# A change to a kernel

A Trainium2 kernel in Tile. Each change is traced through the code before it is run; then its result is given, and at the end why.

## The inputs

From the reference program:

~~~python
D_MODEL = 1024
BATCH = 1
SEQ = 512
DEPTH = 2
GRID_W = 64
CTX_LEN = 256
HEAD_DIM = 64
ROPE_THETA = 10000.0
Q_BLOCK = 128
EPS = 1e-6
B_WIDTH = D_MODEL // 4
B_GROUPS = 4
B_GROUP_DIM = B_WIDTH // B_GROUPS
POOL_WINDOWS = (2, 4, 8, 16)
A_WIDTH = D_MODEL - B_WIDTH
A_Q_HEADS = A_WIDTH // HEAD_DIM
A_KV_HEADS = A_Q_HEADS // 3
A_GROUP = A_Q_HEADS // A_KV_HEADS
A_KV_WIDTH = A_KV_HEADS * HEAD_DIM
A_IN_WIDTH = A_WIDTH + 2 * A_KV_WIDTH + B_WIDTH
D_CH = D_MODEL // 4
C_QK_DIM = HEAD_DIM
C_V_DIM = 2 * HEAD_DIM
C_WIDTH = D_MODEL - D_CH
C_HEADS = C_WIDTH // C_V_DIM
CONV_WIDTH = 31
C_IN_WIDTH = 3 * C_WIDTH + 2 * D_CH
FFN_HIDDEN = -(-8 * D_MODEL // (3 * 256)) * 256
ALPHA = (2.0 * DEPTH) ** 0.25
BETA = (8.0 * DEPTH) ** -0.25
F32 = jnp.float32
RET_HEADS = 4
RET_HEAD_DIM = D_MODEL // 2 // RET_HEADS
RET_VALUE_DIM = D_MODEL // 2 // RET_HEADS
RET_CHUNK = 128
RET_WIDTH = RET_HEADS * RET_VALUE_DIM
WIN_Q_HEADS = 8
WIN_KV_HEADS = 2
WINDOW = 128
N_GROUPS = 4
def setup_inputs(seed=0):
    out = dict(first_inputs(seed))
    for name, value in second_inputs(seed + 1).items():
        if name != "x":
            out[name + "_2"] = value
    return out
def setup_inputs(seed=0):
    import zlib
    import numpy as np
    out = dict(_drawn_inputs(seed))
    spreads = {}
    factors = {'ctx': 2.786,
     'ab_q_gain': 8.0,
     'ab_k_gain': 8.0,
     'ab_pool_scale': 7.62,
     'cd_lambda_q1': 3.876,
     'cd_lambda_k1': 8.0,
     'cd_lambda_q2': 8.0,
     'cd_lambda_k2': 8.0,
     'cd_subln_gain': 6.868,
     'cd_conv_b': 8.0,
     'cd_conv_ln_g': 8.0,
     'cd_conv_ln_b': 25.54,
     'ada_b': 3.278,
     'ret_gn_gain_2': 7.971,
     'sink_logit_2': 21.692,
     'router_coarse_b_2': 20.701,
     'router_fine_b_2': 7.745}
    for name, (base, spread) in spreads.items():
        noise = np.random.default_rng([zlib.crc32(name.encode()), seed]).standard_normal(out[name].shape)
        drawn = base * np.exp(spread * noise) if base else spread * noise
        out[name] = jnp.asarray(drawn.astype(out[name].dtype))
    for name, factor in factors.items():
        out[name] = (out[name] * factor).astype(out[name].dtype)
    return out
~~~

## The kernel

This version passes the check below. Parts that the changes do not touch are left out, as marked.

~~~python
import math
from contextlib import ExitStack
import numpy as np
import concourse.bass as bass
import concourse.tile as tile
from concourse import mybir
from concourse.bass import ds
from concourse._compat import with_exitstack
F32 = mybir.dt.float32
F32R = mybir.dt.float32r
BF16 = mybir.dt.bfloat16
I32 = mybir.dt.int32
AF = mybir.ActivationFunctionType
ALU = mybir.AluOpType
AX = mybir.AxisListType
PSUM = bass.MemoryType.PSUM
P = 128
D = 1024
KB = D // P
N_LAT, N_CTX = 512, 256
N_ALL = N_LAT + N_CTX
ALPHA = (2.0 * 2) ** 0.25
# ... lines 23 to 62 left out
        for n, t0, tiles in ((N_CTX, 0, 2), (N_LAT, 2, 4)):
# ... lines 64 to 93 left out
    def at(self, part, k, c0, n, nk=1):
# ... lines 95 to 102 left out
class Kern:
    PAGES, PAIRS = 29, 4
    def __init__(self, ctx, tc, I, out, dbg):
        self.ctx, self.tc, self.nc, self.I, self.out, self.dbg = ctx, tc, tc.nc, I, out, dbg or {}
        e = ctx.enter_context
        self.per = e(tc.tile_pool(reuse_waits="tile", name="per", bufs=1))
        self.rawp = e(tc.tile_pool(reuse_waits="tile", name="rawp", bufs=4))
        self.small = e(tc.tile_pool(reuse_waits="tile", name="small", bufs=4))
        self.half = e(tc.tile_pool(reuse_waits="tile", name="half", bufs=3))
        self.ring = e(tc.tile_pool(reuse_waits="tile", name="ring", bufs=self.PAIRS))
        self.arena = e(tc.tile_pool(reuse_waits="tile", name="arena", bufs=self.PAGES))
        self.ps = e(tc.tile_pool(reuse_waits="tile", name="ps", bufs=4, space=PSUM))
    def pt(self, name, shape, dt=F32):
        return self.per.tile(shape, dt, name=name, tag=name, bufs=1)
    def sm(self, shape, name, dt=F32, bufs=4):
        return self.small.tile(shape, dt, name=name, tag=name, bufs=bufs)
    def pg(self, shape, dt, name):
        return self.arena.tile(shape, dt, name=name, tag="pg")
    def hp(self, shape, name, dt=F32, ring="ha"):
        return self.half.tile(shape, dt, name=name, tag=ring, bufs=2 if ring == "ha" else 3)
    def rg(self, shape, dt, name, r):
        return self.ring.tile(shape, dt, name=name, tag=f"r{r}")
    def b1(self, name="b1"):
        return self.ps.tile([P, 512], F32, name=name, tag="b1", bufs=4)
    def b2(self, name="b2"):
        return self.ps.tile([P, 1024], F32, name=name, tag="b2", bufs=2)
    def raw(self, src, a, b, eng=None):
        t = self.rawp.tile([P, 2048], F32, name="raw", tag="raw")
        v = t[:, :a * b].rearrange("p (a b) -> p a b", a=a)
        (eng or self.nc.sync).dma_start(v, src)
        return v
    def bc_row(self, row_ap, n, name, scale=None):
# ... lines 135 to 147 left out
    def split(self, src, shape, name="w"):
        nc = self.nc
        hi, lo = self.rg(shape, F32R, name + "h", 0), self.rg(shape, F32R, name + "l", 1)
        nc.scalar.activation(hi, src, AF.Copy)
        nc.vector.tensor_sub(lo, src, hi.bitcast(F32))
        return hi, lo
# ... lines 154 to 158 left out
    def mm3(self, out, ah, al, bh, bl, start, stop):
        mm = self.nc.tensor.matmul
        mm(out, ah, bh, start=start, stop=False)
        mm(out, ah, bl, start=False, stop=False)
        mm(out, al, bh, start=False, stop=stop)
    def evac_hilo(self, hi, lo, ps, scale=None):
# ... lines 165 to 171 left out
    def put_cat(self, cat, k0, nk, c0, ps, scale=None):
# ... lines 173 to 181 left out
        nc, I = self.nc, self.I
# ... lines 183 to 187 left out
        self.ident = self.sq[:, 0, :]
# ... lines 189 to 192 left out
        ps = self.b1()
# ... lines 194 to 199 left out
        nc, I = self.nc, self.I
# ... lines 201 to 213 left out
        ps = self.b1()
# ... lines 215 to 229 left out
        nc, I = self.nc, self.I
# ... lines 231 to 257 left out
    def mod_cols(self, l, which, lc, lnkey, name):
# ... lines 259 to 266 left out
        else:
            lg = self.col(lnkey[0], lnkey[2]).rearrange("p (q j) -> p q j", q=2)
# ... lines 269 to 293 left out
        nc.scalar.activation(z, x, AF.Identity, bias=sd[:, 2:3], scale=sd[:, 1:2])
# ... lines 295 to 329 left out
    def proj_tile(self, parts, X, t0, n, name="pj"):
        ps = self.b1(name)
# ... lines 332 to 356 left out
    def ffn(self, l, X, tiles, first, x, g2, pre, tail):
        nc, I = self.nc, self.I
# ... lines 359 to 365 left out
        def gemm1(pr):
# ... lines 367 to 369 left out
            chunks = first if pr == 0 else ([(0, N_CTX)] if has_ctx else []) + [(N_CTX, N_LAT)]
            W = {}
            for c0, n in chunks:
                for j in range(2):
                    if j not in W:
                        W[j] = (self.split(rg[:, :, j * P:(j + 1) * P], [P, KB, P]),
                                self.split(ra[:, :, j * P:(j + 1) * P], [P, KB, P]))
                    if c0 >= N_CTX and H[1][j] is None:
                        H[1][j] = self.pg([P, 2, 512], F32R, "hl")
                    ps = self.b2("ag")
                    for o, (wh, wl) in ((512, W[j][0]), (0, W[j][1])):
                        for k in range(KB):
                            self.mm3(ps[:, o:o + n], wh[:, k, :], wl[:, k, :], X.at(0, k, c0, n), X.at(1, k, c0, n),
                                     k == 0, k == KB - 1)
# ... lines 384 to 387 left out
                    nc.scalar.activation(hh, sg[:, :n], AF.Copy)
                    nc.vector.tensor_sub(hpart(H, j, 1, c0, n), sg[:, :n], hh.bitcast(F32))
            return H
        def gemm2(pr, H, tail):
            rw = self.raw(w_out[pr * 256:(pr + 1) * 256, :].rearrange("(j p) f -> p j f", p=P), 2, D)
            wp = [self.split(rw[:, j, :].rearrange("p (a f) -> p a f", a=2), [P, 2, 512]) for j in range(2)]
            if pr == npair - 1:
                pre()
            for t in tiles:
                for o in range(2):
                    ps = self.b1("y")
                    for j in range(2):
                        self.mm3(ps, hpart(H, j, 0, t * P, P), hpart(H, j, 1, t * P, P), wp[j][0][:, o, :], wp[j][1][:, o, :],
# ... lines 401 to 416 left out
    def rope_pair(self, x, C, S, m, w):
        nc = self.nc
        g, h = x.shape[1], x.shape[2]
# ... lines 420 to 423 left out
        for a in range(m):
            for s in range(2):
                nc.gpsimd.tensor_mul(ov[:, :, :, a, s, :], xv[:, :, :, a, 1 - s, :],
                                     sv[:, :, a, s, :].unsqueeze(2).to_broadcast([P, g, h, w]))
        nc.vector.tensor_mul(t1, x, C.unsqueeze(2).to_broadcast([P, g, h, 2 * m * w]))
        nc.vector.tensor_add(x, t1, t2)
    def rms_heads(self, x, d, eng=None):
        nc = self.nc
        g = x.shape[1]
# ... lines 433 to 437 left out
        ss = self.sm([P, 2, 16], "ss")
        nc.vector.reduce_sum(ss[:, 0, :g], sq, axis=AX.X)
        nc.scalar.activation(ss[:, 0, :g], ss[:, 0, :g], AF.Sqrt, bias=self.eps[:, 0:1], scale=1.0 / d)
        nc.vector.reciprocal(ss[:, 1, :g], ss[:, 0, :g])
        nc.vector.tensor_mul(x, x, ss[:, 1, :g].unsqueeze(2).to_broadcast([P, g, d]))
    def flip(self, dst, srcs, eng):
        nc = self.nc
        ps = self.b1("fl")
        n = len(srcs) * P
        for j, s in enumerate(srcs):
            nc.tensor.transpose(ps[:, j * P:(j + 1) * P], s.bitcast(F32), self.ident)
        if eng == 0:
            nc.scalar.activation(dst, ps[:, :n], AF.Copy)
        else:
            nc.vector.tensor_copy(dst, ps[:, :n])
    def flip_rows(self, pr, s_n, PT, c0):
        nc = self.nc
        for a in range(0, s_n, 4):
            b = min(s_n, a + 4)
            tp = self.b1("pt")
            for s in range(a, b):
                nc.tensor.transpose(tp[:, (s - a) * P:(s - a + 1) * P], pr[:, s * P:(s + 1) * P], self.ident)
            src = tp[:, :(b - a) * P].rearrange("p (s q) -> p s q", q=P)
            if a == 0:
                nc.scalar.activation(PT[:, a:b, c0:c0 + P], src, AF.Copy)
            else:
                nc.vector.tensor_copy(PT[:, a:b, c0:c0 + P], src)
    def soft_exp(self, ps, n, scale):
        nc = self.nc
        nm = self.sm([P, 4], "nm")
        nc.vector.tensor_reduce(nm[:, 0:1], ps[:, :n], axis=AX.X, op=ALU.max, negate=True)
        if scale != 1.0:
            nc.vector.tensor_scalar(nm[:, 1:2], nm[:, 0:1], scale, None, op0=ALU.mult)
        b = nm[:, 1:2] if scale != 1.0 else nm[:, 0:1]
        pr = self.rg([P, 768], F32, "pr", 0)
        nc.scalar.activation(pr[:, :n], ps[:, :n], AF.Exp, bias=b, scale=scale, accum_out=nm[:, 2:3])
        nc.vector.reciprocal(nm[:, 3:4], nm[:, 2:3])
        return pr, nm
    def x_load(self, ts, src):
        self.x = {t: self.pg([P, D], F32, f"x{t}") for t in ts}
# ... lines 478 to 483 left out
        I = self.I
        return I["ctx"][0, t * P:(t + 1) * P, :] if t < 2 else I["x"][0, (t - 2) * P:(t - 1) * P, :]
    def start0(self):
        nc, tc = self.nc, self.tc
        steps = self.ada_start(0)
        x0 = [self.pg([P, D], F32, "x0") for t in range(6)]
        for t in range(6):
            nc.scalar.dma_start(x0[t], self.x_src(t))
        lat = [self.pg([P, 2, 512], F32, "xr") for _ in range(4)]
        cx = [self.pg([P, 4, 256], F32, "xr") for _ in range(2)]
        for t in range(6):
            for h in range(2):
                ps = self.b1("tr")
                for j in range(4):
                    k = 4 * h + j
                    nc.tensor.transpose(ps[:, j * P:(j + 1) * P], x0[t][:, k * P:(k + 1) * P], self.ident)
                if t < 2:
                    nc.scalar.activation(cx[h][:, :, t * P:(t + 1) * P], ps.rearrange("p (k f) -> p k f", k=4), AF.Copy)
                else:
                    for i in range(2):
                        nc.scalar.activation(lat[2 * h + i][:, :, (t - 2) * P:(t - 1) * P],
                                             ps[:, 256 * i:256 * i + 256].rearrange("p (k f) -> p k f", k=2), AF.Copy)
        for s in steps[:8]:
            s()
        GB = [self.mod_cols(0, 0, lc, None, f"m0{lc}") for lc in range(2)]
        X = XT(self)
        for lc in (1, 0):
            G, B = GB[lc]
            c0, n = (0, 256) if lc else (256, 512)
            for k in range(KB):
                v = cx[k // 4][:, k % 4, :] if lc else lat[k // 2][:, k % 2, :]
                h = X.at(0, k, c0, n)
                nc.scalar.activation(h, v, AF.Identity, bias=B[:, k:k + 1], scale=G[:, k:k + 1])
                nc.vector.tensor_scalar(v, v, G[:, k:k + 1], B[:, k:k + 1], op0=ALU.mult, op1=ALU.add)
                nc.vector.tensor_sub(X.at(1, k, c0, n), v, h.bitcast(F32))
        return X, steps[8:]
    def layer0(self, X, extra):
        nc, I = self.nc, self.I
        extra = list(extra)
        RL = [self.pg([P, 4, 4, 64], F32, "RL") for _ in range(4)]
# ... lines 524 to 530 stand in the diff
        nc.gpsimd.tensor_scalar(gq, gq, 0.125, None, op0=ALU.mult)
        tab = self.pg([P, 2, 2, 4, 64], F32, "tab")
        for i, g in enumerate((gq, gk)):
            nc.gpsimd.tensor_mul(tab[:, i, 0], rope[:, :, 0:64], g.unsqueeze(1).to_broadcast([P, 4, 64]))
            for a in range(2):
                for s in range(2):
                    o = 32 * a + 16 * s
                    q = 32 * a + 16 * (1 - s)
                    nc.gpsimd.tensor_mul(tab[:, i, 1, :, o:o + 16], rope[:, :, 64 + o:80 + o],
                                         g[:, q:q + 16].unsqueeze(1).to_broadcast([P, 4, 16]))
        vu = [self.pg([P, 2, 512], F32, "vu") for _ in range(3)]
        def norm_rot(o):
            r = RC[o]
            self.rms_heads(r.rearrange("p t h d -> p (t h) d"), 64)
            for h0, nh, g in ((0, 8, gq),) if o == 0 else ((0, 4, gq), (4, 4, gk)):
                nc.vector.tensor_mul(r[:, :, h0:h0 + nh, :], r[:, :, h0:h0 + nh, :],
                                     g.unsqueeze(1).unsqueeze(1).to_broadcast([P, 2, nh, 64]))
# ... lines 548 to 550 left out
        def sink(o):
            def f(t, ps):
                if o == 2:
                    nc.scalar.activation(vu[t // 2][:, t % 2, :], ps, AF.Copy)
                    return
                if t < 2:
                    nc.scalar.activation(RC[o][:, t], ps.rearrange("p (h d) -> p h d", d=64), AF.Copy)
                    return
                for i in range(2):
                    nc.scalar.activation(RL[2 * o + i][:, t - 2], ps[:, 256 * i:256 * i + 256].rearrange("p (h d) -> p h d", d=64), AF.Copy)
# ... lines 561 to 574 left out
        for t0, nt in ((0, 2), (2, 4)):
# ... lines 576 to 580 left out
            for b in range(2):
                ps = self.b1("pool")
# ... lines 583 to 591 left out
                nc.scalar.activation(pl[:, :n], ps[:, :n], AF.Copy)
                ps = self.b1("mix")
                nc.tensor.matmul(ps[:, :n], wpool[:, b, :], pl[:, :n], start=True, stop=True)
                self.evac_hilo(cat.at(0, 6 + b, t0 * P, n), cat.at(1, 6 + b, t0 * P, n), ps[:, :n], scale=self.vs[:, b:b + 1])
        def halves(h):
            return (slice(0, 2), RC[h // 8][:, :, h % 8, :]), (slice(2, 6), RL[h // 4][:, :, h % 4, :])
        def flip_k(kv):
            kT = []
            ks = [self.rg([P, 6, 2, 64], F32R, "ks", 1) for _ in range(2)]
            for ts, r in halves(12 + kv):
                rk = r.unsqueeze(2).to_broadcast([P, ts.stop - ts.start, 2, 64])
                nc.scalar.activation(ks[0][:, ts], rk, AF.Copy)
# ... lines 604 to 610 left out
        def flip_q(h):
            qs = self.rg([P, 6, 2, 64], F32R, "qs", 1)
            for ts, r in halves(h):
                nc.scalar.activation(qs[:, ts, 0, :], r, AF.Copy)
# ... lines 615 to 619 left out
        def weigh(hp, t):
            n = (2 if t < 2 else 6) * P
            out = []
            for h in (2 * hp, 2 * hp + 1):
                ps = self.b2("sc")
# ... lines 625 to 633 left out
        def attend(hp, t, rows):
# ... lines 635 to 639 left out
            ps = self.b1("o")
# ... lines 641 to 649 left out
        for hp in range(6):
            for t in range(6):
                rows = weigh(hp, t)
                for _ in range(min(2, len(extra))):
                    extra.pop(0)()
# ... lines 655 to 663 left out
        while extra:
            extra.pop(0)()
# ... lines 666 to 671 left out
    def residual(self, tiles, gain, bias):
        gb, bb = self.bc_row(gain, D, "lng", ALPHA), self.bc_row(bias, D, "lnb", ALPHA)
        for t in tiles:
            self.affine(self.nc.gpsimd, self.x[t], self.x[t], gb, bb)
    def first(self):
        nc, I = self.nc, self.I
        X, steps = self.start0()
        tiles = range(6)
# ... lines 680 to 682 left out
        for t in tiles:
            nc.gpsimd.tensor_scalar(x[t], x[t], ALPHA, None, op0=ALU.mult)
        g1 = [self.bc_row(self.mrow[0][c:c + 1, 2 * D:3 * D], D, "g1") for c in range(2)]
        GB = [self.mod_cols(0, 1, c, ("ln1_g", "ln1_b", 0), f"m1{c}") for c in range(2)]
        X = XT(self)
# ... lines 688 to 694 left out
        def pre():
# ... lines 696 to 704 left out
        self.ffn(0, X, tiles, ((0, N_CTX), (N_CTX, N_LAT)), x, [g2[c] for c in lc], pre, tail)
# ... lines 706 to 711 left out
        X = XT(self)
# ... lines 713 to 728 left out
    def layer1(self, X):
        nc, I = self.nc, self.I
# ... lines 731 to 740 left out
        def put_heads(dst, t, ps, scale=1.0):
# ... lines 742 to 789 left out
        def s_u(t, ps):
# ... lines 791 to 793 left out
            tp = self.b1("zt")
# ... lines 795 to 879 left out
        nc, I = self.nc, self.I
# ... lines 881 to 928 left out
    def decay(self):
        nc, I = self.nc, self.I
        a = I["ret_decay_logit_2"]
        x = self.sm([P, 8], "dlx", bufs=1)
        nc.gpsimd.dma_start(x, bass.AP(tensor=a.tensor, offset=a.offset, ap=[[0, P], [1, 8]]))
# ... lines 934 to 936 left out
        nc.scalar.activation(y, w, AF.Exp, scale=-1.0)
# ... lines 938 to 947 left out
        lg = self.sm([P, 8], "dlg", bufs=1)
# ... lines 949 to 962 left out
    def even(self, X):
        nc, I = self.nc, self.I
# ... lines 965 to 976 left out
        sl = I["sink_logit_2"]
        nc.gpsimd.dma_start(sink, bass.AP(tensor=sl.tensor, offset=sl.offset, ap=[[0, P], [1, 8]]))
# ... lines 979 to 982 left out
        def s_qb(t, ps):
            for i in range(2):
                nc.scalar.activation(QB[i][:, t - 2], ps[:, 256 * i:256 * i + 256].rearrange("p (h d) -> p h d", d=64), AF.Copy,
                                     scale=0.125)
                if t == 5:
                    self.rope_pair(QB[i], rope[1][:, :, 0:64], rope[1][:, :, 64:128], 1, 32)
        def s_a(dst, scale):
            def f(t, ps):
# ... lines 991 to 995 left out
                tp = self.b1("tr")
# ... lines 997 to 1032 left out
        def window(t, qT, kT):
# ... lines 1034 to 1038 left out
            for h in range(8):
# ... lines 1040 to 1043 left out
                ps = self.b1("ws")
# ... lines 1045 to 1052 left out
                nc.vector.reduce_max(nm[:, 0, h:h + 1], ps[:, :n], axis=AX.X)
# ... lines 1054 to 1060 left out
            for pair in range(4):
                PT = self.pg([P, 2, 3, P], F32, "wPT")
                for i in range(2):
                    h = 2 * pair + i
                    nc.vector.tensor_scalar(prs[h], prs[h], nm[:, 4, h:h + 1], None, op0=ALU.mult)
                    tp = self.b1("wt")
                    for s in range(nb):
                        nc.tensor.transpose(tp[:, s * P:(s + 1) * P], prs[h][:, s * P:(s + 1) * P], self.ident)
                    if i:
                        nc.vector.tensor_copy(PT[:, i, :nb, :], tp[:, :n].rearrange("p (s q) -> p s q", q=P))
                    else:
                        nc.scalar.activation(PT[:, i, :nb, :], tp[:, :n].rearrange("p (s q) -> p s q", q=P), AF.Copy)
                ps = self.b1("wo")
# ... lines 1074 to 1081 left out
        kaT = [self.pg([P, 2, 512], F32, "kaT") for _ in range(2)]
# ... lines 1083 to 1090 left out
        va = [self.pg([P, 2, 512], F32, "va") for _ in range(2)]
        self.proj(w_in, 1024, 512, X, lat, s_v)
        gng = self.bc_row(I["ret_gn_gain_2"][0:1], 512, "gng")
        ga = [self.pg([P, 2, 512], F32, "ga") for _ in range(2)]
        self.proj(w_in, 1536, 512, X, lat, s_g)
        Y = [self.pg([P, 2, 4, P], F32, "Y") for _ in range(2)]
        for h in range(4):
            AT = [self.pg([P, 2, 512], F32, "AT") for _ in range(2)]
            for jb in range(4):
                ps = self.b1("rs")
                nc.tensor.matmul(ps, kaT[h // 2][:, h % 2, jb * P:(jb + 1) * P], qaT[h // 2][:, h % 2, :], start=True, stop=True)
                nc.vector.tensor_mul(AT[jb // 2][:, jb % 2, :], ps, E[h][:, 384 - P * jb:896 - P * jb])
            ps = self.b1("ry")
# ... lines 1104 to 1107 left out
            mv = self.sm([P, 4, 2], "gmv")
            for t in range(4):
                st = self.sm([P, 6], "gst")
                nc.vector.bn_stats(st, ps[:, t * P:(t + 1) * P])
                nc.vector.bn_aggr(mv[:, t, :], st)
            sd = self.sm([P, 2, 4], "gsd")
# ... lines 1114 to 1118 left out
        for t in range(4):
            y = Y[t // 2][:, t % 2]
            nc.vector.tensor_mul(y, y, ga[t // 2][:, t % 2, :].rearrange("p (h d) -> p h d", d=P))
            tp = self.b1("yt")
            for h in range(4):
                nc.tensor.transpose(tp[:, h * P:(h + 1) * P], y[:, h, :], self.ident)
            self.put_cat(cat, 0, 4, N_CTX + t * P, tp.rearrange("p (h d) -> p h d", d=P))
        return cat
    def dft_consts(self):
        I = self.I
        u = self.raw(I["c_dft_s"].rearrange("(k p) f -> p k f", p=P), 4, 512)
        s = [self.split_pg(u[:, 2 * i:2 * i + 2, :], [P, 2, 512], "dft") for i in range(2)]
        u = self.raw(I["c_dft_d"].rearrange("(k p) f -> p k f", p=P), 2, 512)
        return s, self.split_pg(u, [P, 2, 512], "dft")
    def fourier(self, xs, consts):
        nc = self.nc
        cs_, (dh, dl) = consts
        G, B = self.col("ln2_gain_2", 0), self.sm([P, 2, KB], "dc", bufs=1)
        nc.vector.tensor_scalar(B[:, 0], self.col("ln2_bias_2", 0), math.sqrt(512.0), None, op0=ALU.mult)
        X = XT(self)
        for g in range(4):
            ah, al = self.pg([P, 2, 512], F32R, "ah"), self.pg([P, 2, 512], F32R, "al")
            for b in range(2):
                f0 = (2 * g + b) * P
                ps = self.b1("f1")
                for t in range(4):
                    sh, sl = cs_[t // 2]
                    self.mm3(ps, xs[t][0][:, f0:f0 + P], xs[t][1][:, f0:f0 + P], sh[:, t % 2, :], sl[:, t % 2, :], t == 0, t == 3)
# ... lines 1147 to 1149 left out
                nc.vector.tensor_scalar(v, ps[:, 0:1], G[:, k:k + 1], B[:, 0, k:k + 1], op0=ALU.mult, op1=ALU.add)
                nc.scalar.activation(h0, v, AF.Copy)
                nc.vector.tensor_sub(al[:, b, 0:1], v, h0.bitcast(F32))
            for b in range(2):
                k = 2 * g + b
                cs, sn = slice(b * P, (b + 1) * P), slice(256 + b * P, 256 + (b + 1) * P)
                pq = self.b2("f2")
                for j in range(2):
                    self.mm3(pq[:, 0:258], dh[:, j, cs], dl[:, j, cs], ah[:, j, 0:258], al[:, j, 0:258], j == 0, j == 1)
                for j in range(2):
                    self.mm3(pq[:, 512:768], dh[:, j, sn], dl[:, j, sn], ah[:, j, 256:512], al[:, j, 256:512], j == 0, j == 1)
                q = self.hp([P, 256], "fq")
                nc.scalar.activation(q, pq[:, 512:768], AF.Copy)
# ... lines 1163 to 1167 left out
                nc.scalar.activation(h, y, AF.Copy)
                nc.gpsimd.tensor_sub(X.at(1, k, N_CTX, N_LAT), y, h.bitcast(F32))
        return X
    def moe_consts(self):
        nc = self.nc
        def io(name, shape, pattern, base, cm, dt=F32):
            t = self.pt(name, shape, dt)
            nc.gpsimd.iota(t, pattern=pattern, base=base, channel_multiplier=cm, allow_small_or_imprecise_dtypes=True)
# ... lines 1176 to 1179 left out
        self.pidx = io("pidx", [P, 1], [[0, 1]], 0, 1)
        self.tm = io("tm", [P, 4, 32], [[1, 4], [0, 32]], -32, 0)
        self.trib = self.pt("trib", [P, 2, P], BF16)
        nc.vector.tensor_copy(self.trib[:, 0, :], self.sq[:, 1, :])
        nc.vector.memset(self.trib[:, 1, :], 1.0)
    def mix_out(self, l, w, cat):
        I, x, nc = self.I, self.x, self.nc
        self.xTf = [self.pg([P, 2, 512], F32, "xTf") for _ in range(4)]
        self.xg = self.tc.dram_tile([N_LAT, D], F32, name=f"xg{l}")
        G, B = self.col("ln1_gain_2", l), self.col("ln1_bias_2", l)
        gb = self.bc_row(I["ln1_gain_2"][l:l + 1], D, "lng")
        bb = self.bc_row(I["ln1_bias_2"][l:l + 1], D, "lnb")
        wr = self.pg([P, KB + 1, 36], F32, "wr")
        nc.scalar.dma_start(wr[:, 0:KB, 0:4], I["router_coarse_w_2"][l].rearrange("(k p) e -> p k e", p=P))
        nc.scalar.dma_start(wr[:, 0:KB, 4:36], I["router_fine_w_2"][l].rearrange("(k p) e -> p k e", p=P))
        for nm, c0, n in (("router_coarse_b_2", 0, 4), ("router_fine_b_2", 4, 32)):
            a = I[nm][l:l + 1]
# ... lines 1197 to 1202 stand in the diff
                ps = self.b1("tr")
                for j in range(4):
                    nc.tensor.transpose(ps[:, j * P:(j + 1) * P], z[:, (4 * h + j) * P:(4 * h + j + 1) * P], self.ident)
                for j in range(4):
                    k = 4 * h + j
                    dst, src = self.xTf[k // 2][:, k % 2, (t - 2) * P:(t - 1) * P], ps[:, j * P:(j + 1) * P]
                    if h:
# ... lines 1210 to 1231 stand in the diff
        def sc(i, n):
            return scr[:, i, :4 * n].rearrange("p (t e) -> p t e", t=4)
        L, FM, oh0, oh1, M, T2 = (sc(i, 36 if i == 0 else 32) for i in range(6))
        C, F = L[:, :, 0:4], L[:, :, 4:36]
        def b4(a, n):
            return a.unsqueeze(2).to_broadcast([P, 4, n])
        def first_max(oh, src, m, n, w):
            nc.vector.reduce_max(m, src, axis=AX.X)
            nc.vector.tensor_tensor(oh, src, b4(m, n), op=ALU.is_equal)
            nc.vector.tensor_mul(oh, oh, w.unsqueeze(1).to_broadcast([P, 4, n]))
            v = self.sm([P, 4], "fm")
            nc.vector.reduce_max(v, oh, axis=AX.X)
            nc.vector.tensor_tensor(oh, oh, b4(v, n), op=ALU.is_equal)
        ohg, cm, ec = tl([P, 4, 4], "ohg"), tl([P, 4], "cm"), tl([P, 4, 4], "ec")
        first_max(ohg, C, cm, 4, self.wt[:, 0:4])
        pen = tl([P, 4, 4], "pen")
        nc.vector.tensor_scalar(pen, ohg, -1.0, 1.0e30, op0=ALU.add, op1=ALU.mult)
        F4, M4 = F.rearrange("p t (g e) -> p t g e", g=4), FM.rearrange("p t (g e) -> p t g e", g=4)
        nc.vector.tensor_tensor(M4, F4, ohg.unsqueeze(3).to_broadcast([P, 4, 4, 8]), op=ALU.mult)
        nc.vector.tensor_tensor(M4, M4, pen.unsqueeze(3).to_broadcast([P, 4, 4, 8]), op=ALU.add)
        m1, m2 = tl([P, 4], "m1"), tl([P, 4], "m2")
        first_max(oh0, FM, m1, 32, self.wt)
        nc.vector.scalar_tensor_tensor(FM, oh0, -3.0e30, FM, op0=ALU.mult, op1=ALU.add)
        first_max(oh1, FM, m2, 32, self.wt)
        nc.vector.tensor_add(M, oh0, oh1)
        Mb = tl([P, 4, 32], "Mb", BF16)
        nc.vector.tensor_copy(Mb, M)
        ps = self.b1("cnt")
        for t in range(4):
            for u in range(t + 1):
                nc.tensor.matmul(ps[:, t * 32:(t + 1) * 32], self.trib[:, 0 if u == t else 1, :], Mb[:, u, :],
                                 start=(u == 0), stop=(u == t))
        for t in range(4):
            nc.tensor.matmul(ps[:, 128:160], self.trib[:, 1, :], Mb[:, t, :], start=(t == 0), stop=(t == 3))
        nc.vector.scalar_tensor_tensor(T2.rearrange("p t e -> p (t e)"), ps[:, 0:128], 1.0, M.rearrange("p t e -> p (t e)"),
                                       op0=ALU.add, op1=ALU.mult)
        nc.vector.tensor_scalar(self.posm, T2, -1.0, None, op0=ALU.add)
# ... lines 1269 to 1277 stand in the diff
        nc.vector.reduce_sum(pg, ec, axis=AX.X)
        nc.vector.reciprocal(pg, pg)
        g = tl([P, 4, 4], "g")
        nc.vector.tensor_sub(g[:, 0], m2, m1)
        nc.scalar.activation(g[:, 1], g[:, 0], AF.Exp)
        nc.vector.tensor_scalar(g[:, 0], g[:, 1], 1.0, None, op0=ALU.add)
        nc.vector.reciprocal(g[:, 0], g[:, 0])
        nc.vector.tensor_mul(g[:, 2], g[:, 0], pg)
        nc.vector.tensor_mul(g[:, 3], g[:, 1], g[:, 2])
        nc.vector.tensor_mul(oh0, oh0, b4(g[:, 2], 32))
# ... lines 1288 to 1297 stand in the diff
            return self.small.tile(shape, dt, name=name, tag=name, bufs=1)
        va = tl([P, 3, 32], "va")
        for i in range(3):
            nc.vector.tensor_scalar(va[:, i, :], cnt, float(P * (i + 1)), None, op0=ALU.is_gt)
        no = tl([P, 1], "no")
        nc.vector.reduce_sum(no, va, axis=AX.XY)
        nc.vector.tensor_mul(va, va, self.cand)
        top, e8, c8, t8 = tl([P, 8], "top"), tl([P, 8], "e8"), tl([P, 8], "c8"), tl([P, 8], "t8")
        nc.vector.max(top, va.rearrange("p a b -> p (a b)"))
        nc.vector.tensor_scalar(e8, top, -1.0, 1000.0, op0=ALU.mult, op1=ALU.add)
        nc.vector.tensor_scalar(c8, e8, 32.0, None, op0=ALU.is_ge)
        nc.vector.tensor_scalar(t8, e8, 64.0, None, op0=ALU.is_ge)
        nc.vector.tensor_add(c8, c8, t8)
        nc.vector.scalar_tensor_tensor(e8, c8, -32.0, e8, op0=ALU.mult, op1=ALU.add)
# ... lines 1312 to 1318 stand in the diff
            pe, inf = self.posm[:, :, e:e + 1], self.info[:, :, e, :]
# ... lines 1320 to 1362 stand in the diff
        h = self.hp([P, 4, P], "h", ring="hb")
        sg = self.hp([P, 512], "sg")
        nc.scalar.activation(sg, pgu[:, 0:512], AF.Silu)
        nc.vector.tensor_mul(h.rearrange("p k f -> p f k"), sg.rearrange("p (f k) -> p f k", k=4),
                             pgu[:, 512:1024].rearrange("p (f k) -> p f k", k=4))
        tp = self.b1("ht")
        for j in range(4):
            nc.tensor.transpose(tp[:, j * P:(j + 1) * P], h[:, j, :], self.ident)
        hl = self.pg([P, 2, 4, P], F32R, "htl")
        self.evac_hilo(hl[:, 0], hl[:, 1], tp.rearrange("p (j s) -> p j s", j=4))
# ... lines 1373 to 1381 stand in the diff
                for o in range(2):
# ... lines 1383 to 1390 stand in the diff
        x = self.x
# ... lines 1392 to 1403 stand in the diff
            ev = nc.values_load(self.tabi[0:1, 0, ds(i, 1)], min_val=0, max_val=31,
                                skip_runtime_bounds_check_because="an entry of the list of valid chunks")
            off = self.sm([P, 1], "off", bufs=1)
            nc.vector.tensor_copy(off, self.tabf[:, ds(i, 1)])
            slot = self.slots(ev, XE[2], off)
            self.expert_down(l, yb, ev, slot, self.expert_up(l, ev, slot))
        sc, hid = [], {}
        for e in range(N_EXP + 1):
# ... lines 1412 to 1418 stand in the diff
                    tc.declare_no_dep(s.ins, o.ins, reason="each slot has a row of its own")
                sc.append(s)
            if e == N_EXP - 3:
                late()
        ys = {}
        for t in range(4):
            ys[t] = [self.pg([P, D], F32, "ys") for _ in range(2)]
            for k in range(2):
                (nc.sync if k else nc.scalar).dma_start(ys[t][k], yb[k * N_LAT + t * P:k * N_LAT + (t + 1) * P, :])
        for t in range(4):
            xt = x[t + 2]
            for k in range(2):
                self.wide(lambda e, c: e.tensor_add(xt[:, c], xt[:, c], ys[t][k][:, c]))
            done(t, self.ln_z(xt, 1))
    def wide(self, op):
        op(self.nc.vector, slice(0, 704))
        op(self.nc.gpsimd, slice(704, D))
    def second(self, X):
        nc, I = self.nc, self.I
# ... lines 1438 to 1443 left out
        def done0(t, z):
            xs[t] = self.split_pg(z, [P, D], "fx")
            x[t + 2] = z
        self.moe(0, lambda: st.update(dft=self.dft_consts()), done0)
        X = self.fourier(xs, st["dft"])
# ... lines 1449 to 1451 left out
        def rows():
            st["g"] = self.bc_row(I["ln2_gain_2"][1:2], D, "lng")
            st["b"] = self.bc_row(I["ln2_bias_2"][1:2], D, "lnb")
# ... lines 1455 to 1459 left out
def whole(k):
    k.consts()
    k.second(k.first())
# ... lines 1463 to 1465 left out
_OUT = ((1, N_LAT, D), "float32")
_NAMES = [
# ... lines 1468 to 1472 left out
    "router_coarse_b_2", "router_fine_w_2", "router_fine_b_2", "expert_w_gate_2", "expert_w_up_2", "expert_w_down_2",
]
def kernel(**inputs):
# ... lines 1476 to 1481 left out
    for name, a in given.items():
        arrays[f"in_{name}_dram"] = a
        aps[name] = nc.dram_tensor(f"in_{name}_dram", a.shape, mybir.dt.from_np(a.dtype), kind="ExternalInput").ap()
# ... lines 1485 to 1488 left out
~~~

## The check

Each version is built for the chip and then run in the instruction-level simulator with its race detector on. The run must end, and the outputs must be finite and agree with the reference within bounds. A version can fail by a data race, a semaphore race, a deadlock, NaN or inf, wrong values, a read of memory that it has not written, or a refusal by the build. The simulator fills memory that was never written with NaN and refuses most reads of bytes that still belong to an earlier tile. Tile gives a tile its slot at its first write; tiles of one tag take their slots in the order in which the code first writes them, while other ready work may be reordered; a deadlock over slots is found when the kernel is built.

## Change 1, to the kernel above

~~~diff
--- before.py
+++ after.py
@@ -524,7 +524,8 @@
         RC = [self.pg([P, 2, 8, 64], F32, "RC") for _ in range(2)]
         rope = self.pg([P, 4, 128], F32, "rope")
         nc.gpsimd.dma_start(rope, I["c_rope"][:, :, 0:128])
-        gq, gk = self.sm([P, 64], "gq", bufs=1), self.sm([P, 64], "gk", bufs=1)
+        gqk = self.pg([P, 2, 64], F32, "gqk")
+        gq, gk = gqk[:, 0, :], gqk[:, 1, :]
         for g, nm in ((gq, "ab_q_gain"), (gk, "ab_k_gain")):
             a = I[nm]
             nc.gpsimd.dma_start(g, bass.AP(tensor=a.tensor, offset=a.offset, ap=[[0, P], [1, 64]]))
@@ -1197,6 +1198,12 @@
             nc.scalar.dma_start(wr[:, KB, c0:c0 + n], bass.AP(tensor=a.tensor, offset=a.offset, ap=[[0, P], [1, n]]))
         self.scr = self.pg([P, 7, 144], F32, "scr")
         logits = self.scr[:, 0, :].rearrange("p (t e) -> p t e", t=4)
+        def logit(t):
+            ps = self.b2("lg")
+            for k in range(KB):
+                nc.tensor.matmul(ps[:, 0:36], self.xTf[k // 2][:, k % 2, (t - 2) * P:(t - 1) * P], wr[:, k, :],
+                                 start=(k == 0), stop=(k == KB - 1))
+            nc.vector.tensor_add(logits[:, t - 2, :], ps[:, 0:36], wr[:, KB, :])
         def after(t):
             z = self.ln_z(x[t], 1)
             for h in range(2):
@@ -1210,22 +1217,18 @@
                         nc.scalar.activation(dst, src, AF.Identity, bias=B[:, k:k + 1], scale=G[:, k:k + 1])
                     else:
                         nc.vector.tensor_scalar(dst, src, G[:, k:k + 1], B[:, k:k + 1], op0=ALU.mult, op1=ALU.add)
-            ps = self.b2("lg")
-            for k in range(KB):
-                nc.tensor.matmul(ps[:, 0:36], self.xTf[k // 2][:, k % 2, (t - 2) * P:(t - 1) * P], wr[:, k, :],
-                                 start=(k == 0), stop=(k == KB - 1))
-            nc.vector.tensor_add(logits[:, t - 2, :], ps[:, 0:36], wr[:, KB, :])
+            if t > 2:
+                logit(t - 1)
             self.affine(nc.vector if t == 5 else nc.gpsimd, x[t], z, gb, bb)
-            xp = self.pg([P, KB, P], F32, "xp")
-            nc.scalar.activation(xp, x[t].rearrange("p (f k) -> p k f", k=KB), AF.Copy)
-            nc.scalar.dma_start(self.xg[(t - 2) * P:(t - 1) * P, :], xp.rearrange("p k f -> p (k f)"))
+            nc.sync.dma_start(self.xg[(t - 2) * P:(t - 1) * P, :], x[t])
         self.out_proj(w, cat, range(2, 6), x, None, after)
+        logit(5)
     def route(self, l):
         nc, I = self.nc, self.I
         def tl(shape, name, dt=F32):
             return self.small.tile(shape, dt, name=name, tag=name, bufs=1)
         self.posm = tl([P, 4, 32], "posm")
-        self.info = tl([P, 4, 32, 6], "info", BF16)
+        self.info, self.gates = tl([P, 4, 32, 3], "info", BF16), tl([P, 4, 32, 3], "gates", BF16)
         self.tabf = tl([P, 8], "tabf")
         self.tabi = tl([1, 2, 8], "tabi", I32)
         scr = self.scr
@@ -1269,9 +1272,18 @@
         cnt = tl([P, 32], "cntb")
         nc.vector.tensor_copy(cnt, ps[:, 128:160])
         nc.vector.tensor_mul(T2, M, self.tm)
-        nc.vector.tensor_copy(self.info[:, :, :, 5], T2)
+        nc.vector.tensor_copy(self.info[:, :, :, 2], T2)
         nc.vector.scalar_tensor_tensor(self.info[:, :, :, 0], oh1, 4.0, T2, op0=ALU.mult, op1=ALU.add)
         nc.vector.tensor_scalar(self.info[:, :, :, 1], M, self.pidx, None, op0=ALU.mult)
+        self.gate_src = C, cm, ec, m1, m2, oh0, oh1
+        return cnt
+    def gate_parts(self):
+        nc = self.nc
+        C, cm, ec, m1, m2, oh0, oh1 = self.gate_src
+        def tl(shape, name):
+            return self.small.tile(shape, F32, name=name, tag=name, bufs=1)
+        def b4(a, n):
+            return a.unsqueeze(2).to_broadcast([P, 4, n])
         nc.vector.tensor_tensor(ec, C, b4(cm, 4), op=ALU.subtract)
         nc.scalar.activation(ec, ec, AF.Exp)
         pg = tl([P, 4], "pg")
@@ -1288,10 +1300,9 @@
         nc.vector.tensor_mul(oh1, oh1, b4(g[:, 3], 32))
         nc.vector.tensor_add(oh0, oh0, oh1)
         for i in range(3):
-            nc.vector.tensor_copy(self.info[:, :, :, 2 + i], oh0)
+            nc.vector.tensor_copy(self.gates[:, :, :, i], oh0)
             if i < 2:
-                nc.vector.tensor_sub(oh0, oh0, self.info[:, :, :, 2 + i])
-        return cnt
+                nc.vector.tensor_sub(oh0, oh0, self.gates[:, :, :, i])
     def overflow_table(self, cnt):
         nc = self.nc
         def tl(shape, name, dt=F32):
@@ -1312,7 +1323,7 @@
         nc.vector.tensor_scalar(self.tabf, c8, 128.0, 128.0, op0=ALU.mult, op1=ALU.add)
         nc.vector.tensor_copy(self.tabi[:, 0, :], e8[0:1])
         nc.vector.tensor_copy(self.tabi[:, 1, :], no[0:1].to_broadcast([1, 8]))
-    def slots(self, e, xe, off=None):
+    def slots(self, e, xe, off=None, gated=True):
         nc = self.nc
         sel = self.sm([P, 4, P], "sele", BF16, bufs=2)
         if off is None:
@@ -1320,43 +1331,62 @@
         else:
             pe = self.sm([P, 4, 1], "pe", bufs=1)
             nc.vector.tensor_scalar(pe, self.posm[:, :, ds(e, 1)], off, None, op0=ALU.subtract)
-            inf = self.sm([P, 4, 6], "inf", BF16, bufs=1)
+            inf = self.sm([P, 4, 3], "inf", BF16, bufs=1)
             nc.vector.tensor_copy(inf, self.info[:, :, ds(e, 1), :].rearrange("p t o c -> p t (o c)"))
         for t in range(4):
             nc.vector.tensor_scalar(sel[:, t, :], self.iota_s, pe[:, t, :], None, op0=ALU.is_equal)
         ps = self.b1("inf")
         for t in range(4):
-            nc.tensor.matmul(ps[:, 0:6], sel[:, t, :], inf[:, t, :], start=(t == 0), stop=(t == 3))
-        iv = self.sm([P, 10], "iv")
-        nc.vector.tensor_copy(iv[:, 0:6], ps[:, 0:6])
-        nc.vector.scalar_tensor_tensor(iv[:, 6:7], iv[:, 5:6], 128.0, iv[:, 1:2], op0=ALU.mult, op1=ALU.add)
-        nc.vector.scalar_tensor_tensor(iv[:, 7:8], iv[:, 0:1], 128.0, iv[:, 1:2], op0=ALU.mult, op1=ALU.add)
-        nc.vector.tensor_scalar(iv[:, 8:9], iv[:, 6:7], 0.0, self.pidx, op0=ALU.is_ge, op1=ALU.mult)
+            nc.tensor.matmul(ps[:, 0:3], sel[:, t, :], inf[:, t, :], start=(t == 0), stop=(t == 3))
+        iv = self.sm([P, 6], "iv")
+        nc.vector.tensor_copy(iv[:, 0:3], ps[:, 0:3])
+        nc.vector.scalar_tensor_tensor(iv[:, 3:4], iv[:, 2:3], 128.0, iv[:, 1:2], op0=ALU.mult, op1=ALU.add)
+        nc.vector.scalar_tensor_tensor(iv[:, 4:5], iv[:, 0:1], 128.0, iv[:, 1:2], op0=ALU.mult, op1=ALU.add)
+        nc.vector.tensor_scalar(iv[:, 5:6], iv[:, 3:4], 0.0, self.pidx, op0=ALU.is_ge, op1=ALU.mult)
         idx = self.sm([P, 2], "idx", I32)
-        nc.vector.tensor_scalar(idx, iv[:, 6:8], 4096.0, iv[:, 8:9], op0=ALU.add, op1=ALU.add)
-        nc.vector.reduce_sum(iv[:, 9:10], iv[:, 2:5], axis=AX.X)
+        nc.vector.tensor_scalar(idx, iv[:, 3:5], 4096.0, iv[:, 5:6], op0=ALU.add, op1=ALU.add)
         nc.gpsimd.indirect_dma_start(out=xe, out_offset=None, in_=self.xg[:, :],
                                      in_offset=bass.IndirectOffsetOnAxis(ap=idx[:, 0:1], axis=0),
                                      bounds_check=N_LAT - 1, oob_is_err=False)
-        return xe, idx, iv[:, 9:10]
-    def units(self, name, l, e, k):
+        return xe, idx, self.gate(e, sel) if gated else sel
+    def gate(self, e, sel):
+        nc = self.nc
+        gat = self.gates[:, :, e, :] if isinstance(e, int) else self.sm([P, 4, 3], "gat", BF16, bufs=1)
+        if not isinstance(e, int):
+            nc.vector.tensor_copy(gat, self.gates[:, :, ds(e, 1), :].rearrange("p t o c -> p t (o c)"))
+        ps = self.b1("gat")
+        for t in range(4):
+            nc.tensor.matmul(ps[:, 0:3], sel[:, t, :], gat[:, t, :], start=(t == 0), stop=(t == 3))
+        g = self.sm([P, 1], "gate")
+        nc.vector.reduce_sum(g, ps[:, 0:3], axis=AX.X)
+        return g
+    def unit(self, name, l, e, k, u):
         es = slice(e, e + 1) if isinstance(e, int) else ds(e, 1)
         w = self.I[name][l, es].rearrange("o (p k) f -> p (o k) f", p=P)
-        return [self.raw(w[:, u * k // 2:(u + 1) * k // 2, :], k // 2, 4096 // k) for u in range(2)]
-    def expert_up(self, l, e, slot):
-        nc = self.nc
-        xe = slot[0]
+        return self.raw(w[:, u * k // 2:(u + 1) * k // 2, :], k // 2, 4096 // k)
+    def preload(self, l):
+        r = {("expert_w_gate_2", 1): None, ("expert_w_up_2", 0): None}
+        g = self.unit("expert_w_gate_2", l, 0, 8, 0)
+        for name, u in r:
+            r[name, u] = self.unit(name, l, 0, 8, u)
+        return r, [self.split(g[:, 2 * s:2 * s + 2, :], [P, 2, 512]) for s in range(2)]
+    def expert_up(self, l, e, slot, pre=None):
+        nc = self.nc
+        xk = slot[0].rearrange("p (f k) -> p k f", k=KB)
         xh, xl = self.pg([P, KB, P], F32R, "xeh"), self.pg([P, KB, P], F32R, "xel")
         for h in range(2):
             tp = self.b1("xt")
             for j in range(4):
-                nc.tensor.transpose(tp[:, j * P:(j + 1) * P], xe[:, (4 * h + j) * P:(4 * h + j + 1) * P], self.ident)
+                nc.tensor.transpose(tp[:, j * P:(j + 1) * P], xk[:, 4 * h + j, :], self.ident)
             self.evac_hilo(xh[:, 4 * h:4 * h + 4, :], xl[:, 4 * h:4 * h + 4, :], tp.rearrange("p (k s) -> p k s", k=4))
         pgu = self.b2("gu")
         for o, name in ((0, "expert_w_gate_2"), (512, "expert_w_up_2")):
-            for u, r in enumerate(self.units(name, l, e, 8)):
+            for u in range(2):
+                first = pre and o + u == 0
+                if not first:
+                    r = pre and pre[0].get((name, u)) or self.unit(name, l, e, 8, u)
                 for s in range(2):
-                    wh, wl = self.split(r[:, 2 * s:2 * s + 2, :], [P, 2, 512])
+                    wh, wl = pre[1][s] if first else self.split(r[:, 2 * s:2 * s + 2, :], [P, 2, 512])
                     for j in range(2):
                         k = 4 * u + 2 * s + j
                         self.mm3(pgu[:, o:o + 512], xh[:, k, :], xl[:, k, :], wh[:, j, :], wl[:, j, :], k == 0, k == KB - 1)
@@ -1373,9 +1403,9 @@
         return hl
     def expert_down(self, l, yb, e, slot, hl):
         nc = self.nc
-        xe, idx, gate = slot
         pd = [self.b1("dn"), self.b1("dn")]
-        for u, r in enumerate(self.units("expert_w_down_2", l, e, 4)):
+        for u in range(2):
+            r = self.unit("expert_w_down_2", l, e, 4, u)
             for j in range(2):
                 wh, wl = self.split(r[:, j, :].rearrange("p (a f) -> p a f", a=2), [P, 2, 512])
                 k = 2 * u + j
@@ -1383,8 +1413,8 @@
                     self.mm3(pd[o], hl[:, 0, k, :], hl[:, 1, k, :], wh[:, o, :], wl[:, o, :], k == 0, k == 3)
         y = self.pg([P, D], F32, "y")
         for o in range(2):
-            nc.scalar.activation(y[:, o * 512:(o + 1) * 512], pd[o], AF.Identity, scale=gate)
-        return nc.gpsimd.indirect_dma_start(out=yb[:, :], out_offset=bass.IndirectOffsetOnAxis(ap=idx[:, 1:2], axis=0),
+            nc.scalar.activation(y[:, o * 512:(o + 1) * 512], pd[o], AF.Identity, scale=slot[2])
+        return nc.gpsimd.indirect_dma_start(out=yb[:, :], out_offset=bass.IndirectOffsetOnAxis(ap=slot[1][:, 1:2], axis=0),
                                             in_=y, in_offset=None, bounds_check=2 * N_LAT - 1, oob_is_err=False)
     def moe(self, l, late, done):
         nc, tc = self.nc, self.tc
@@ -1392,12 +1422,13 @@
         XE = [self.pg([P, D], F32, "XE") for _ in range(3)]
         for b in XE:
             nc.gpsimd.memset(b, 0.0)
-        for t in range(2, 6):
-            nc.gpsimd.tensor_scalar(x[t], x[t], ALPHA, None, op0=ALU.mult)
         cnt = self.route(l)
         yb = tc.dram_tile([2 * N_LAT, D], F32, name=f"yb{l}")
-        sl = [self.slots(e, XE[e % 3]) for e in range(2)]
+        sl = [self.slots(e, XE[e], gated=False) for e in range(2)]
         self.overflow_table(cnt)
+        self.gate_parts()
+        sl = [(xe, idx, self.gate(e, sel)) for e, (xe, idx, sel) in enumerate(sl)]
+        pre = self.preload(l)
         n = nc.values_load(self.tabi[0:1, 1, 0:1], min_val=0, max_val=7,
                            skip_runtime_bounds_check_because="chunks past the first hold over 128 of 1024 slots each")
         with tc.For_i(0, n) as i:
@@ -1412,7 +1443,9 @@
             if e + 2 < N_EXP:
                 sl.append(self.slots(e + 2, XE[(e + 2) % 3]))
             if e < N_EXP:
-                hid[e] = self.expert_up(l, e, sl[e])
+                hid[e] = self.expert_up(l, e, sl[e], None if e else pre)
+            if 2 <= e < 6:
+                nc.scalar.activation(x[e], x[e], AF.Copy, scale=ALPHA)
             if e > 0:
                 s = self.expert_down(l, yb, e - 1, sl[e - 1], hid.pop(e - 1))
                 for o in sc:
~~~

### Trace

1. The hunks, in order.
   - layer0: `gq`, `gk` become two slices of one arena page `gqk` (tag "pg") in place of two small tiles.
   - mix_out: the router matmuls move into `logit(t)`, called one tile late, then `logit(5)` after `out_proj`. Page `xp` is removed, and `xg` gets `x[t]` in natural order on sync.
   - route: `info` shrinks from 6 to 3 columns, and a new small tile `gates` [P,4,32,3] BF16 appears. The gate arithmetic moves to `gate_parts`.
   - slots/gate: `iv` is 6 wide. Gates have their own matmul (b1 "gat"), tile "gat" (bufs 1) and tile "gate" (bufs 4).
   - unit/preload/expert_up: three `raw` loads and two splits are made before the `For_i`. The transposes read a strided view of XE.
   - expert_down: `slot[2]`, `slot[1]`, with units loaded one by one.
   - moe: the ALPHA scale moves from Pool before `route` to ScalarE at e = 2..5.

2. Does `gqk` overfill the 29 pages? Each page is 4096 bytes. First-write order is rope, gqk, tab, then RC/RL/vu from the sinks. Counting X as hi and lo of 8 x 768 fp32 gives 48 KiB, or 12 pages (the XT lines are left out). During projection that makes 12 + RL 4 + RC 2 + vu 3 + rope, gqk, tab 3 = 24. Earlier, x0 (6), lat and cx (6) are released by transposes and modulation, which do not need gqk. Its printed readers, the `tab` products and `norm_rot`, belong to the projection phase. `norm_rot`'s call sites are left out, but nothing printed keeps the page into attention. The slices take `unsqueeze` and `[:, q:q+16]` as 2-D views. No shortage follows from the printed lines.

3. Is every logit column written before `route`? `after(2)` calls none; after(3), (4), (5) call logit(2), (3), (4); then `logit(5)`. Columns t-2 = 0..3 are each written once. `logit(t-1)` reads xTf columns filled by the previous `after`. "lg" stays on b2 with 2 slots, released by its `tensor_add`. Removing `xp` frees a page.

4. Feature order. Previously `xp` held x as (k f) with feature f*8+k at chunk k, column f. Now `xg` is natural and `slot[0].rearrange("p (f k) -> p k f", k=KB)` picks f*8+k for `xk[:, k, :]`, a step of 8 fp32 elements. After the transpose, partition f holds feature f*8+k. Weights are `(p k) f -> p (o k) f`, row p*8+k, so they match. A single element step along the partition is a legal operand; the cost is only cachelines.

5. Index columns. Old: 5 = T2, 0 = 4*oh1+T2, 1 = M*pidx. New: 2 = T2, 0 and 1 unchanged. `iv[3] = iv[2]*128+iv[1]`, `iv[4] = iv[0]*128+iv[1]`, `iv[5]` is the empty-slot correction, and `idx = iv[3:5]+4096+iv[5]`. These equal the former 6, 7, 8. Columns 0..5 are all written before being read. The matmul moves 3 bf16 columns; the start is a multiple of 6 bytes, element aligned.

6. Do gate inputs survive until `gate_parts`? C, oh0 and oh1 are views of the `scr` page; cm, ec, m1, m2 are small tiles with one buffer. Between route and gate_parts only `slots(0)`, `slots(1)` and `overflow_table` run, with tags sele, iv, idx, va, no, top, e8, c8, t8. None repeats those names. M was formed from oh0+oh1 earlier, and T2 was consumed into info, so rescaling oh0 later spoils nothing. `gates[i]` is the same three-term bf16 split. PSUM columns 0:3 are summed into an F32 `g`. All three matmul columns are written by the start/stop group.

7. `sele` has bufs=2 and `gated=False` returns sel. slots(0) and slots(1) hold both slots until gate(0) and gate(1), and no third sele is written before them. The loop's `slots(ev)` then takes a freed one. For "gate", bufs 4: in trip e the live ones are e-1, e, e+1, and `slots(e+2)` makes the fourth; `expert_down(e-1)` then frees one. At e=30, 31 and 32 nothing is added. In the For_i, sl[0] and sl[1] plus the loop's own make 3. `idx` has the same count.

8. Can preload starve the loop? Raw has 4 slots: g, gate1, up0 are written; g is freed by its two splits, leaving two held and two free. The loop body's 6 raws, each consumed by its splits, cycle through those two free slots. Slots come from a free pool, not a fixed rotation, so no loop raw must wait for gate1. Rings r0 and r1 have 4 slots: two pairs held by `pre[1]`, two cycling. At e=0, `first` is true only for o=0, u=0; gate1 and up0 come from the dictionary, and up1 needs one new raw. The dictionary is iterated while only existing keys are assigned, which is legal Python. A `get` hit must count as true; nothing printed gives the view a falsy value.

9. Does holding loads across the For_i break the back-edge semaphore reset? The gathers of sl[0] and sl[1] were already issued before this loop and read after it; Tile places the semaphores for the new DMAs in the same manner, and each tile's reader is a traced instruction.

10. XE and xg. `slots(e, XE[e])` for e=0,1 equals e % 3. The loop uses XE[2]; `slots(2)` rewrites it after that, with the WAR traced. `xg` is a Tile DRAM tile, so the gather depends on the four sync writes. Moving from ACT to sync loses no order, because queue order was never the guarantee: the Trainium skill's DMA page says completion semaphores, not a shared queue, order dependent DMAs.

11. ALPHA. `if 2 <= e < 6` scales x[2]..x[5] once each, in place, the same tile element by element. Earlier access is the `xg` DMA read; later access is `xt` after the expert loop. Both are traced through x. The gather needs unscaled rows and takes them from xg. Copy with a float scale appears already as `scale=0.125`.

12. Space and operands. gq and gk give back 512 bytes; info 1536 becomes 768+768; iv and inf shrink; gat and gate are tiny. No growth. `scale=slot[2]` is a [P,1] F32 SBUF operand, whole rather than sliced, as `self.pidx` and `off` already are on VectorE. Pool gains no PSUM access. "gat" takes one of four b1 banks and is released at its reduce, never while waiting for another.

13. Weighing: no fault is met on any path. The riskiest new access is the preloaded raws and splits held over the loop; `self.unit(name, l, e, 8, u)` in the body needs only the free slots that the two splits of `g` and the fourth buffer leave. Unseen page counts in layer0 and the accepted form of `slot[2]` are the residue. The forecast is a pass.

Verdict before the run: it passes the check (chance of passing: 86 in 100).

### Result

The version deadlocked.

~~~text
DeadlockException: Deadlock detected!
Tile raw_17273 (needed by I-17202, BassTileLoopBlock from kernel.py::1434) is waiting for a slot of tag 'raw' (without tag= or offset=, a tile's tag is its name) of pool 'rawp' (bufs=4); only 2 of that tag's slots are held (by raw_17183, raw_17185), but this control-flow block can't start until as many are free as its body uses.
If the tiles on a line above must be live at the same time, raise bufs= for their tag or give some of them another tag.
  line 1519, in kernel: with tile.TileContext(nc) as tc:
~~~

## Trying a fix

The message says that the `For_i` block needs a slot of 'raw' for raw_17273, that two of `bufs=4` are held by raw_17183 and raw_17185, and that the block starts only when as many are free as its body uses. `preload` loads three units before the loop. The splits release `g`; gate unit 1 and up unit 0 have their readers in `expert_up(0)`, after the loop, so two stay held. The body loads two gate, two up and two down units, six tiles that take all four slots; only two are free. The changed line `pre = self.preload(l)` before `tc.For_i` set it off. Step 8 let the body cycle through two slots. The same slip covers tags r0 and r1: `pre[1]` holds two of four pairs while the body makes twelve. The loop has to start with both rings empty. Moving the call behind it frees both without more SBUF.

~~~diff
--- before.py
+++ after.py
@@ -1429,5 +1429,4 @@
         self.gate_parts()
         sl = [(xe, idx, self.gate(e, sel)) for e, (xe, idx, sel) in enumerate(sl)]
-        pre = self.preload(l)
         n = nc.values_load(self.tabi[0:1, 1, 0:1], min_val=0, max_val=7,
                            skip_runtime_bounds_check_because="chunks past the first hold over 128 of 1024 slots each")
@@ -1439,4 +1438,5 @@
             slot = self.slots(ev, XE[2], off)
             self.expert_down(l, yb, ev, slot, self.expert_up(l, ev, slot))
+        pre = self.preload(l)
         sc, hid = [], {}
         for e in range(N_EXP + 1):
~~~

No raw, r0 or r1 tile is then held over the block. After it, `g`, gate unit 1, up unit 0 and later up unit 1 fit four raw slots, and two held pairs leave two for the next splits. The preload still precedes `slots(2)` and expert 0. Across the loop only two of four `gate` and `idx` slots stay held, with one more used inside. The remaining risk is a fault elsewhere in the large change that the build error hid. Chance of passing: 88 in 100.

The patched version passed the check.

The run confirms that the program builds and passes once `preload` stands after the loop; it was not run on a chip. The patch cures the fault for the check and gives up starting expert 0's early loads and splits before the `For_i`. "The loop has to start with both rings empty" says too much: the message asks for as many free slots as the body uses, and "take all four slots" is likely, not printed. No run tested r0 and r1 alone.

## Why change 1 failed

The rule comes from the message, here for a tag none of whose held tiles the body uses: a control-flow block starts only when as many slots of the tag are free as its body uses. A tile that is written before `with tc.For_i(0, n) as i:` holds its slot over that start if its reader stands behind the block and is not reordered ahead of it. Before the change `units` loaded inside each expert call, so no raw with a later reader was held there.

On a chip. The build stops while the instructions are being ordered, so no program exists and nothing reaches a chip.

The trace in hindsight. Step 8 went wrong. It asked the right question, counted two held and two free correctly, then concluded "so no loop raw must wait for gate1", which the message contradicts. That treats the body as straight-line code whose tiles are granted one by one.

The printed code showed what differed from before: 'raw', r0 and r1 tiles with readers after the loop. What was held there earlier, such as two of four `idx` slots, left room for the single one the body takes.

Step 8 also passed the ring pairs in `pre[1]`, though the body splits too. The message names no such tag; it is likely the same fault, and the patched version removes it together with the first.

Step 9 looked only at semaphores over the loop. Step 13 named the right access as riskiest but repeated the count of step 8, that the body "needs only the free slots" left over, and forecast a pass.

To carry over. When tiles are written before a `For_i` or another control-flow block and read only after it, subtract the held slots of each tag from its `bufs` and compare the rest with all the slots the body uses, since by the message the block starts only when that many are free. The count stops at `bufs`: the patched body makes six 'raw' tiles and builds with `bufs=4`.
